# A change to a kernel

A Trainium2 kernel in Tile. Each change is traced through the code before it is run; then its result is given, and at the end why.

## The inputs

From the reference program:

~~~python
D_MODEL = 1024
BATCH = 1
SEQ = 1024
DEPTH = 1
GRID_W = 64
N_Q_HEADS = 8
N_KV_HEADS = 2
HEAD_DIM = 64
ATTN_WIDTH = N_Q_HEADS * HEAD_DIM
KV_WIDTH = N_KV_HEADS * HEAD_DIM
Q_BLOCK = 128
ROPE_THETA = 10000.0
DN_HEADS = 8
DN_HEAD_DIM = 64
DN_WIDTH = DN_HEADS * DN_HEAD_DIM
CONV_WIDTH = 5
CHUNK = 64
N_BRANCHES = 2
N_EXPERTS = 16
CAPACITY_FACTOR = 2
D_EXPERT = 1024
EPS = 1e-6
IN_SPLITS = (ATTN_WIDTH, KV_WIDTH, KV_WIDTH, DN_WIDTH, DN_WIDTH, DN_WIDTH, DN_WIDTH, 2 * DN_HEADS, 2 * DN_HEADS, N_BRANCHES * D_MODEL)
D_IN = sum(IN_SPLITS)
kernel_name = "hybrid_gqa_gdn_ec_moe_block"
_drawn_inputs = setup_inputs
def setup_inputs(seed: int = 0) -> dict:
    key = jax.random.key(seed)
    ks = jax.random.split(key, 24)
    f32 = jnp.float32
    def nrm(k, shape, fan_in):
        return jax.random.normal(k, shape, f32) * (fan_in ** -0.5)
    def gain(k, shape):
        return 1.0 + 0.02 * jax.random.normal(k, shape, f32)
    dt = jnp.exp(jax.random.uniform(ks[11], (DEPTH, 2, DN_HEADS), f32, np.log(1e-3), np.log(1e-1)))
    return {
        'x': jax.random.normal(ks[0], (BATCH, SEQ, D_MODEL), f32),
        'c': jax.random.normal(ks[1], (BATCH, D_MODEL), f32),
        'w_ada': nrm(ks[2], (DEPTH, D_MODEL, 6 * D_MODEL), D_MODEL),
        'b_ada': 0.01 * jax.random.normal(ks[3], (DEPTH, 6 * D_MODEL), f32),
        'norm1_w': gain(ks[4], (DEPTH, D_MODEL)),
        'w_in': nrm(ks[5], (DEPTH, D_MODEL, D_IN), D_MODEL),
        'q_norm_w': gain(ks[6], (DEPTH, HEAD_DIM)),
        'k_norm_w': gain(ks[7], (DEPTH, HEAD_DIM)),
        'conv_w': nrm(ks[8], (DEPTH, CONV_WIDTH, 3 * DN_WIDTH), CONV_WIDTH),
        'a_log': jnp.log(jax.random.uniform(ks[9], (DEPTH, 2, DN_HEADS), f32, 1.0, 16.0)),
        'dt_bias': dt + jnp.log(-jnp.expm1(-dt)),
        'dn_norm_w': gain(ks[10], (DEPTH, DN_HEAD_DIM)),
        'w_attn_up': nrm(ks[12], (DEPTH, ATTN_WIDTH, D_MODEL), ATTN_WIDTH),
        'w_dn_up': nrm(ks[13], (DEPTH, DN_WIDTH, D_MODEL), DN_WIDTH),
        'w_o': nrm(ks[14], (DEPTH, D_MODEL, D_MODEL), D_MODEL),
        'norm2_w': gain(ks[15], (DEPTH, D_MODEL)),
        'w_router': nrm(ks[16], (DEPTH, D_MODEL, N_EXPERTS), D_MODEL),
        'w_gate': nrm(ks[17], (DEPTH, N_EXPERTS, D_MODEL, D_EXPERT), D_MODEL),
        'w_up': nrm(ks[18], (DEPTH, N_EXPERTS, D_MODEL, D_EXPERT), D_MODEL),
        'w_down': nrm(ks[19], (DEPTH, N_EXPERTS, D_EXPERT, D_MODEL), D_EXPERT),
    }
def setup_inputs(seed=0):
    import zlib
    import numpy as np
    out = dict(_drawn_inputs(seed))
    spreads = {}
    factors = {'b_ada': 3.378,
     'norm1_w': 3.487,
     'q_norm_w': 8.0,
     'k_norm_w': 8.0,
     'dn_norm_w': 5.019,
     'norm2_w': 2.842}
    for name, (base, spread) in spreads.items():
        noise = np.random.default_rng([zlib.crc32(name.encode()), seed]).standard_normal(out[name].shape)
        drawn = base * np.exp(spread * noise) if base else spread * noise
        out[name] = __import__('jax').numpy.asarray(drawn.astype(out[name].dtype))
    for name, factor in factors.items():
        out[name] = (out[name] * factor).astype(out[name].dtype)
    return out
~~~

## The kernel

This version passes the check below. Parts that the changes do not touch are left out, as marked.

~~~python
from contextlib import ExitStack
import numpy as np
import concourse.bass as bass
import concourse.tile as tile
from concourse import mybir
F = mybir.dt.float32
R = mybir.dt.float32r
I32 = mybir.dt.int32
U32 = mybir.dt.uint32
BF = mybir.dt.bfloat16
AF = mybir.ActivationFunctionType
OP = mybir.AluOpType
AX = mybir.AxisListType
PSUM = bass.MemoryType.PSUM
DRAM = bass.MemoryType.DRAM
D = 1024
S = 1024
NT = 8
C_Q, C_K, C_V, C_DQ, C_DK, C_DV, C_DZ, C_BA, C_G = 0, 512, 640, 768, 1280, 1792, 2304, 2816, 2848
EPS = 1e-6
NEXP = 16
CAP = 128
INV = 8
NGA = 5
QKV = 0, 2, 4
DLY = 3
# ... lines 27 to 33 stand in the diff
PLACE = {4: (0, 0), 5: (0, 64), 6: (1, 0), 7: (0, 0)}
JOINS = 5, 7
RING = ['wraw', 'wraw', 'wh', 'wh', 'wl', 'g7', 'g8', 'g3', 'g4', 'g5', 'g6', 'g17', 'g18', 'g12', 'g11', 'g9', 'g10', 'g13', 'e0', 'e1', 'e2', 'hTh4', 'hTh5', 'g1', 'g2', 'g14', 'g15', 'wl', 'g16', 'hTl5', 'g0']
SETS = [('hTh0', 'hTl0'), ('hTh1', 'hTl1'), ('hTh2', 'hTl2'), ('hTh3', 'hTl3')]
EARLY = {1: 4, 2: 3, 5: 4}
FIRST = ((C_BA, 32), (C_DK, 128), (C_DV, 128))
# ... lines 40 to 42 left out
    same = (a // 64) == (b // 64)
# ... lines 44 to 72 left out
class K:
# ... lines 74 to 77 left out
    def pool(self, st, name, bufs=1, space=None, side=None):
        kw = dict(name=name, bufs=bufs)
        if space is not None:
            kw["space"] = space
        if side is not None:
            kw["side"] = side
        if space is not DRAM:
            kw["reuse_waits"] = "tile"
        return st.enter_context(self.tc.tile_pool(**kw))
# ... lines 87 to 97 left out
        for _ in range(3):
# ... lines 99 to 114 left out
    def split(self, pool, src, shape, tag, bufs=None):
        nc = self.nc
        hi = pool.tile(shape, R, name=tag + "h", tag=tag + "h", bufs=bufs)
        lo = pool.tile(shape, R, name=tag + "l", tag=tag + "l", bufs=bufs)
# ... lines 119 to 123 left out
    def setup(self):
# ... lines 125 to 133 left out
        self.ones = cp.tile([128, 128], F, name="ones")
        nc.vector.memset(self.ones, 1.0)
        self.one = cp.tile([128, 1], R, name="one")
        nc.scalar.copy(self.one, self.ones[:, 0:1])
        i = self.i
        rows = cp.tile([128, 128], F, name="rows")
# ... lines 140 to 146 left out
        self.rows = rows
    def start(self):
        nc, i = self.nc, self.i
        with ExitStack() as st:
            pp = self.pa
            xp = self.pool(st, "xload", bufs=3)
            wp = self.pool(st, "adaw", bufs=3)
# ... lines 154 to 160 left out
            for k in range(8):
                wt = wp.tile([128, 2, 8, 128], F, name="wt", bufs=3)
                for s in range(2):
                    c0 = s * D + k * 128
# ... lines 165 to 172 left out
            prow = pp.tile([128, 128], F, name="tr", bufs=2)
# ... lines 174 to 177 left out
            cs = self.cp.tile([128, 8], F, name="cs")
# ... lines 179 to 197 left out
                    pt = pp.tile([128, 4, 128], F, name="tr", bufs=2)
# ... lines 199 to 201 left out
            pj = [self.pair(), self.pair(), [pp.tile([128, 512], F, name="dn", bufs=2) for _ in range(2)]]
            self.hTh, self.hTl = [], []
            def mods(k):
                wt = wts[k]
                acc = wp.tile([128, 2, 128], F, name="acc", bufs=2)
                nc.vector.tensor_scalar(acc, wt[:, :, 0], cs[:, 0:1], None, op0=OP.mult)
                for kk in range(1, 7):
                    nc.vector.scalar_tensor_tensor(acc, wt[:, :, kk], cs[:, kk:kk + 1], acc, op0=OP.mult, op1=OP.add)
                pm = pp.tile([128, 2], F, name="tr", bufs=2)
                for s in range(2):
                    nc.tensor.matmul(pm[:, s:s + 1], wt[:, s, 7], cs[:, 7:8], start=True, stop=False,
                                     skip_group_check=True)
                    nc.tensor.matmul(pm[:, s:s + 1], acc[:, s], self.ones[:, 0:1], start=False, stop=True,
                                     skip_group_check=True)
                mod = sp.tile([128, 2], F, name="mod", bufs=8)
                nc.vector.tensor_add(mod, pm, colt[:, 16 + k:32:8])
                g1 = sp.tile([128, 1], F, name="g1", bufs=8)
                nc.vector.scalar_tensor_tensor(g1, mod[:, 1:2], 1.0, colt[:, 8 + k:9 + k], op0=OP.add, op1=OP.mult)
                return mod, g1
            m = [mods(k) for k in range(2)]
            for k in range(8):
                mod, g1 = m[k]
                hi = self.hp.tile([128, S], R, name=f"hTh{k}")
                lo = self.hp.tile([128, S], R, name=f"hTl{k}")
                nc.scalar.activation(hi, xt[:, k], AF.Identity, bias=mod[:, 0:1], scale=g1)
                h = xp.tile([128, S], F, name="x", bufs=8)
                nc.scalar.activation(h, xt[:, k], AF.Identity, bias=mod[:, 0:1], scale=g1)
                nc.vector.tensor_sub(lo, h, hi.bitcast(F))
                self.hTh.append(hi)
                self.hTl.append(lo)
                if k + 2 < 8:
                    m.append(mods(k + 2))
                for (wh, wl, n), ps in zip(first, pj):
                    self.proj_k(ps, wh, wl, n, k)
            return pj
    def proj_load(self, col, n=128, pool=None, queue=None):
        nc = self.nc
        pool = pool or self.wp
        raw = pool.tile([128, 8, n], F, name="wraw", bufs=2)
        (queue or nc.gpsimd).dma_start(raw[:, :, :n], self.i["w_in"][0, :, col:col + n].rearrange("(k p) c -> p k c", p=128))
        wh = pool.tile([128, 8, n], R, name="wh", bufs=2)
# ... lines 243 to 248 stand in the diff
            for q in range(2):
                self.nc.tensor.matmul(ps[q][:n], w[:, k, :n], x[k][:, q * 512:(q + 1) * 512],
                                      start=(k == 0 and w is wh and x is self.hTh), stop=(k == 7 and w is wl))
    def proj_ahead(self, col):
        self.ahead[col] = self.proj_load(col)
    def proj(self, col, n=128):
        wh, wl = self.ahead.pop(col, None) or self.proj_load(col, n)
        ps = self.pair()
        for k in range(8):
            self.proj_k(ps, wh, wl, n, k)
        return ps
    def dn_group(self, kind, p, ps=None):
        nc, sp = self.nc, self.ap
        col = {"q": C_DQ, "k": C_DK, "v": C_DV}[kind] + p * 128
        g = {"q": 0, "k": 4, "v": 8}[kind] + p
        ps = ps or self.proj(col)
# ... lines 265 to 271 left out
        for t in range(1, 5):
            nc.vector.scalar_tensor_tensor(y, xc[:, t:t + S], w(t), y, op0=OP.mult, op1=OP.add)
        th = sp.tile([128, S], F, name="th", bufs=1)
        nc.scalar.activation(th, y, AF.Tanh, scale=0.5)
        nc.vector.scalar_tensor_tensor(y, th, 1.0, y, op0=OP.add, op1=OP.mult)
        if kind != "v":
            yv = y.rearrange("p (n x c) -> p n x c", x=2, c=64)
            kv = self.kq[p].rearrange("p (n x) s c -> p n x s c", x=2)
            for x in range(2):
                pos = x if kind == "k" else 1 - x
                nc.scalar.copy(kv[:, :, x, pos, :], yv[:, :, x, :])
# ... lines 283 to 286 left out
            pt = self.pa.tile([128, 4, 128], F, name="tr", bufs=2)
# ... lines 288 to 308 left out
        if kind == "k":
# ... lines 310 to 312 left out
            vs = sp.tile([128, 16], F, name="vs", bufs=4)
            nc.vector.scalar_tensor_tensor(vs, r, 0.5, sk, op0=OP.mult, op1=OP.mult)
            self.vs[p] = vs
    def dn_gates(self, ps):
# ... lines 317 to 320 left out
        pt = self.pa.tile([128, NT, 32], F, name="tr", bufs=2)
# ... lines 322 to 354 left out
        gs = self.fp.tile([128, 2, NT, 2, 8], R, name="gs", tag="y", bufs=2)
# ... lines 356 to 360 left out
        eg = sp.tile([128, NT, 2, 16], F, name="eg", tag="sq", bufs=1)
# ... lines 362 to 365 left out
            pe = self.pa.tile([128, NT, 2, 8], F, name="tr", bufs=2)
# ... lines 367 to 370 left out
            pg = self.pa.tile([128, NT, 2, 4], F, name="tr", bufs=2)
# ... lines 372 to 377 left out
        pd = self.pa.tile([128, NT, 2, 8], F, name="tr", bufs=2)
# ... lines 379 to 386 left out
        for d, turn in ((0, lambda a: a), (1, rev1)):
            nc.scalar.copy(gls[:, :, d * 4:d * 4 + 4], turn(gl[:, :, d * 4:d * 4 + 4]))
        egs = self.ab.tile([128, 2, 16, 8], F, name="egs")
        ev = eg.rearrange("p j x e -> p (j x) e")
        for x in range(2):
            for s in range(2):
                lo, hi = (slice(64 * y, 64 * y + 64) for y in ((x + s) % 2, (1 - x + s) % 2))
                nc.scalar.copy(egs[lo, s, x::2, :], ev[lo, x::2, 0:8])
                nc.scalar.copy(egs[hi, s, x::2, :], rev1(ev[hi, 1 - x::2, 8:16]))
        self.egs, self.gls, self.dk = egs, gls, dk
    def dn_scalars(self):
# ... lines 398 to 411 left out
        for x in range(2):
            rows = slice(64 * x, 64 * x + 64)
# ... lines 414 to 426 left out
    def dn_tile(self, j):
        nc, sp = self.nc, self.ap
        pgs = [self.pa.tile([128, 2, 4, 64], F, name="dn", bufs=2) for _ in range(2)]
        for h in range(8):
            p, hp = divmod(h, 2)
            hb = 64 * hp
            for x in range(2):
                kk = self.kq[p][hb:hb + 64, 2 * j + x, x, :]
                qq = self.kq[p][hb:hb + 64, 2 * j + x, 1 - x, :]
                for s, rhs in enumerate((kk, qq)):
                    nc.tensor.matmul(pgs[hp][64 * x:64 * x + 64, s, p, :], kk, rhs, start=True, stop=True,
                                     skip_group_check=True)
        nat = lambda t: t.rearrange("p (q e c) -> p e q c", e=2, c=64)
        for d in range(2):
            inc = (self.LE, self.GE)[d][:, None, 0:64].to_broadcast([128, 8, 64])
            pD = self.pa.tile([128, 512], F, name="tr", bufs=2)
# ... lines 443 to 449 left out
            at = sp.tile([128, 512], F, name="at", bufs=2)
# ... lines 451 to 457 left out
            for x in range(2):
                n = 2 * j + x
                rows = lambda b, e: nn[64 * x + 32 * b:64 * x + 32 * b + 32].rearrange(
# ... lines 461 to 468 left out
    def dn_invert(self, pool, parts):
        nc = self.nc
        nbs, ws, tmps = self.nb, [], []
        for d in range(2):
# ... lines 473 to 477 left out
            ws.append(w)
            tmps.append(pool.tile([128, 2, 32, 32], F, name=f"wtmp{d}"))
        total, cost = sum(q * (32 - q) + 60 for q in range(1, 32)), 0
        for q in range(1, 32):
            sub = []
            with self.tc.manual_schedule(engines={mybir.EngineType.DVE}):
                for d, (nb, w, tmp) in enumerate(zip(nbs, ws, tmps)):
                    j = 32 - q if d == 0 else q - 1
                    rows = slice(0, j) if d == 0 else slice(j + 1, 32)
                    cols = slice(j, 32) if d == 0 else slice(0, j + 1)
                    shp = [128, 2, rows.stop - rows.start, cols.stop - cols.start]
                    t = tmp[:, :, rows, cols]
                    nc.vector.tensor_mul(t, nb[:, :, rows, j:j + 1].to_broadcast(shp),
                                         w[:, :, j:j + 1, cols].to_broadcast(shp))
                    sub.append((w[:, :, rows, cols], t))
# ... lines 493 to 495 left out
            if cost >= total / parts:
                cost -= total / parts
                yield
        for d in range(2):
            nc.sync.dma_start(self.w_d[d], ws[d].rearrange("p b s c -> p (b s c)"))
            nc.scalar.copy(tmps[d][:, 0], ws[d][:, d].rearrange("p s c -> p c s"))
            nc.scalar.dma_start(self.wt_d[d], tmps[d][:, 0].rearrange("p c s -> p (c s)"))
# ... lines 503 to 509 stand in the diff
        self.pt = self.misc.tile([128, 8, 32], F, name="pt")
        t = u("g2", (128, 2, 8, 64), name="W")
        self.W = [t[:, x] for x in range(2)]
        nc.gpsimd.memset(t, 0.0)
        self.Ot = [u(f"g{3 + k}", (128, 2, 512), name="O") for k in range(4)]
        self.kv = [u(f"g{7 + k}", (128, 2, 512), name="kv") for k in range(2)]
        self.sa = u("g9", (128, 2, 8, 64), name="sa")
        self.kqs = [u(f"g{10 + d}", (128, 2, 4, 128), name="kqs") for d in range(2)]
        t = [u(f"g{12 + k}", (128, 2, 8, 64), name="st") for k in range(4)]
        self.X, self.tq, self.mw2 = t[0][:, 0], t[0][:, 1], t[1][:, 0].rearrange("p h c -> p (h c)")
        self.va, self.vb, self.sg = t[1][:, 1], t[2][:, 0], t[2][:, 1]
# ... lines 521 to 527 stand in the diff
    def scan_load(self, t):
        nc = self.nc
        w = self.W[t % 2]
        nf, at, kv = self.nf, self.sa[:, t % 2], self.kv[t % 2]
        kq, quads = [], []
        ns = (t, 15 - t)
        for d, n in enumerate(ns):
            x = n % 2
            src = self.w_d[d].rearrange("(n h) (b s c) -> n b s h c", h=8, b=2, s=32)
            nsrc = self.n_d[d, n].rearrange("h s c -> s h c")
            for b in range(2):
                nc.sync.dma_start(w[64 * x + 32 * b:64 * x + 32 * b + 32, :, b * 32:b * 32 + 32], src[n, b])
            f, o = slice(64 * x + 32 * d, 64 * x + 32 * d + 32), slice(64 * x + 32 - 32 * d, 64 * x + 64 - 32 * d)
            nc.sync.dma_start(nf[f], nsrc)
            nc.sync.dma_start(self.wt[f], self.wt_d[d].rearrange("(n h) (c s) -> n c h s", h=8, s=32)[n])
            quads.append((f, o, slice(32 * d, 32 * d + 32), slice(32 - 32 * d, 64 - 32 * d)))
        for d, n in enumerate(ns):
            r = slice(64 * (n % 2), 64 * (n % 2) + 64)
            k = self.kqs[d][:, t % 2]
            nc.sync.dma_start(k, self.kq_d[n])
            kq.append(k)
            nc.sync.dma_start(kv[r], self.kv_d[n // 2, r])
            nc.sync.dma_start(at[r].rearrange("p h c -> p (h c)"), self.a_d[d, n // 2, r])
        return w, at, kv, kq, nf, quads
    def scan_merge(self, ops):
        nc = self.nc
        w, nf, quads = ops[0], ops[4], ops[5]
        wt, pt = self.wt, self.pt
        pq = self.pa.tile([128, 8, 32], F, name="tr", bufs=2)
        for h in range(8):
            for f, o, cf, co in quads:
                nc.tensor.matmul(pq[o, h], nf[f, h], wt[f, h], start=True, stop=True, skip_group_check=True)
        for f, o, cf, co in quads:
            nc.scalar.activation(pt[o], pq[o], AF.Copy, scale=-1.0)
        yield
        pr = self.pa.tile([128, 8, 32], F, name="tr", bufs=2)
        for h in range(8):
            for f, o, cf, co in quads:
                nc.tensor.matmul(pr[f, h], pt[o, h], w[o, h, co], start=True, stop=True, skip_group_check=True)
        for f, o, cf, co in quads:
            nc.scalar.copy(w[f, :, co], pr[f])
    def scan_step(self, t, ops):
        nc = self.nc
        w, at, kv, kq = ops[:4]
        ns = (t, 15 - t)
        rs = [slice(64 * (n % 2), 64 * (n % 2) + 64) for n in ns]
# ... lines 574 to 589 stand in the diff
        yield
        pv = self.pa.tile([128, 8, 64], F, name="dn", bufs=2)
        for h in range(8):
            for r in rs:
                nc.tensor.matmul(pv[r, h], w[r, h], x[r, h], start=True, stop=True, skip_group_check=True)
        va = self.va
        vb = self.vb
        bs = lambda s: self.bs[:, t, s, :].unsqueeze(2).to_broadcast([128, 8, 64])
# ... lines 598 to 600 left out
        yield
        if t < 15:
            sg = self.sg
            nc.vector.tensor_mul(sg, self.Sc, self.gls[:, t].unsqueeze(2).to_broadcast([128, 8, 64]))
            pu = [self.pa.tile([128, 4, 64], F, name=n, bufs=2) for n in ("dn", "tr")]
            for h in range(8):
                hr = slice(64 * (h % 2), 64 * (h % 2) + 64)
                for d, r in enumerate(rs):
                    nc.tensor.matmul(pu[d][hr, h // 2], kv[r, 0, h * 64:h * 64 + 64], vb[r, h],
# ... lines 610 to 618 stand in the diff
                nc.tensor.matmul(po[os[d], h], at[rs[d], h], va[rs[d], h], start=True, stop=True,
                                 skip_group_check=True)
        nc.vector.tensor_add(ot, tq, po)
    def scan_post(self, m):
        nc = self.nc
        o = self.O(m)
        sq, pool = self.osq, self.misc
        zt = self.zt.rearrange("p (g t) -> p g t", g=4)
        ns = sorted((m, 15 - m), key=lambda n: 1 - n % 2)
        for b, n in enumerate(ns):
# ... lines 629 to 634 stand in the diff
        nc.vector.tensor_scalar(ss, ss, 1.0 / 64, None, op0=OP.mult)
        nc.vector.scalar_tensor_tensor(v, self.ssqs[:, m], 64 * EPS, ss, op0=OP.mult, op1=OP.add)
        r = self.rsqrt(pool, v, 8, "ro")
        on = self.on
        nc.vector.tensor_mul(on, o, r.unsqueeze(2).to_broadcast([128, 8, 64]))
        yield
        pt = self.pa.tile([128, 4, 128], F, name="tr", bufs=2)
        for p in range(4):
            self.transpose(pt[:, p], on[:, 2 * p:2 * p + 2].rearrange("p h c -> p (h c)"))
        dn = self.dnf.rearrange("p (g t) -> p g t", g=4)
        nc.vector.scalar_tensor_tensor(dn, pt, self.colt[:, 92:93], zt, op0=OP.mult, op1=OP.mult)
        for b, n in enumerate(ns):
            nc.sync.dma_start(self.dn_d[:, :, n * 64:n * 64 + 64].rearrange("g p t -> p g t"),
                              dn[:, :, 64 * b:64 * b + 64])
    def rope_weights(self):
        nc, i = self.nc, self.i
        self.rw = self.misc.tile([128, 2, 2, 64], F, name="rw")
        for m, nm in enumerate("qk"):
            w = i[nm + "_norm_w"]
            nc.sync.dma_start(self.rw[:, m, 0], w.to_broadcast([128, 64]))
            wv = w.rearrange("o (a s f) -> o a s f", a=2, s=2)
            tv = self.rw[:, m, 1].rearrange("p (a s f) -> p a s f", a=2, s=2)
            for s in range(2):
                nc.sync.dma_start(tv[:, :, s], wv[:, :, 1 - s].to_broadcast([128, 2, 16]))
        nc.vector.tensor_scalar(self.rw[:, 0], self.rw[:, 0], 0.125, None, op0=OP.mult)
    def attn_prep(self, j, wk, psp):
        nc = self.nc
        sl = slice(j * 128, (j + 1) * 128)
        raw = wk.tile([128, 6, 128], F, name="qraw", bufs=1)
        nc.sync.dma_start(raw, self.qkv_d[:, :, sl].rearrange("g p t -> p g t"))
        rp = wk.tile([128, 2, 64], F, name="rp", bufs=1)
        nc.sync.dma_start(rp.rearrange("p a c -> p (a c)"), self.rope_d[:, j * 128:(j + 1) * 128])
        yield
        tab = wk.tile([128, 2, 2, 64], F, name="tab", bufs=1)
        for m in range(2):
            nc.gpsimd.tensor_mul(tab[:, m], rp, self.rw[:, m])
        pq = psp.tile([128, 512], F, name="tr", bufs=2)
        for g in range(4):
            self.transpose(pq[:, g * 128:(g + 1) * 128], raw[:, g])
        pk = psp.tile([128, 256], F, name="tr", bufs=2)
# ... lines 675 to 692 stand in the diff
            sv = tab[:, m, 1].rearrange("p (a s f) -> p a s f", a=2, s=2)
# ... lines 694 to 712 stand in the diff
            for h in range(4):
                src = hl[:, b * 4 + h].rearrange("p s c -> p (s c)") if b < 2 else \
                    kk[:, h // 2, h % 2].rearrange("p t c -> p (t c)")
                self.transpose(pt[:, h], src)
            t = wk.tile([128, 4, 128], R, name="qst", bufs=2)
# ... lines 718 to 720 left out
    def attn_load(self, bp):
        nc = self.nc
        self.kT = [bp.tile([128, 2, S], R, name=f"kT{a}") for a in range(2)]
        self.qTs = [bp.tile([128, 512], R, name=f"qT{n}") for n in range(2)]
        self.vS = bp.tile([128, NT, 2, 128], R, name="vS")
        self.rv = self.misc.tile([128, 8, NT], F, name="rv")
        nc.sync.dma_start(self.kT[0].bitcast(F), self.kT_d[0:2].rearrange("h p t -> p h t"))
        for n in range(2):
            nc.sync.dma_start(self.qTs[n].bitcast(F), self.qT_d[0, :, n * 512:(n + 1) * 512])
        nc.sync.dma_start(self.vS.bitcast(F), self.vS_d.rearrange("j p (a c) -> p j a c", a=2))
        nc.sync.dma_start(self.kT[1].bitcast(F), self.kT_d[2:4].rearrange("h p t -> p h t"))
    def attn_setup(self):
        self.aP = [self.unit(g, (128, 2, 512), R, name="aP") for g in ("g17", "g18", "g12")]
# ... lines 734 to 736 left out
    def attn_sums(self, g):
# ... lines 738 to 741 left out
        ps = self.pa.tile([128, 512], F, name="dn", bufs=2)
# ... lines 743 to 746 left out
        hi, lo = self.hTh[4 + g], self.hTl[4 + g]
        eng = nc.gpsimd if g < 3 else nc.vector
        for q in range(2):
            qs = slice(q * 512, (q + 1) * 512)
# ... lines 751 to 757 left out
    def attn_scores(self, h, half, i):
# ... lines 759 to 763 left out
        ps = self.pa.tile([128, 2, 512], F, name="pj", bufs=2)
        for s in range(2):
            for kh in range(2):
                nc.tensor.matmul(ps[:, kh], qT[:, i * 128:(i + 1) * 128],
                                 self.kT[a][:, s, kh * 512:(kh + 1) * 512], start=(s == 0), stop=(s == 1),
                                 skip_group_check=True)
        m = self.misc.tile([128, 1], F, name="am", bufs=4)
        ps = ps.rearrange("p a k -> p (a k)")
        nc.vector.reduce_max(m, ps, axis=AX.X, negate=True)
        p = self.unit(("wraw", "wraw", "wh", "wh", "wl", "wl", "g7", "g8")[half * 4 + i], name="ap")
        nc.scalar.activation(p, ps, AF.Exp, bias=m, scale=1.0, accum_out=self.rv[:, h, half * 4 + i:half * 4 + i + 1])
        return p
    def attn_values(self, h, half, ps4, c, po):
        nc = self.nc
        pt = self.pa.tile([128, 4, 128], F, name=PT[c % len(PT)], bufs=2)
# ... lines 779 to 785 left out
        yield
# ... lines 787 to 789 left out
    def attn_out(self, h, half, po):
        b = 64 * (h % 2)
        r, o = slice(b, b + 64), slice(64 - b, 128 - b)
        q = slice(half * 512, (half + 1) * 512)
        t = self.ans[h // 2 % 2]
        self.nc.scalar.copy(t[r, q], po[o])
        self.nc.vector.tensor_add(t[r, q], t[r, q], po[r])
    def mod_tiles(self, mw, macc):
        self.mw, self.macc = mw, macc
    def mods(self, g0, g1):
# ... lines 800 to 805 stand in the diff
            row, q = divmod(g, 2)
            return row, slice(q * 512, (q + 1) * 512), 2 * D + row * D + q * 512
        g, k = divmod(n - DLY, 8)
        if k == 7 and g >= g0:
# ... lines 810 to 820 stand in the diff
            nc.sync.dma_start(self.mod_d[row:row + 1, qs], mb)
        if n < 8 * g1:
            g, k = divmod(n, 8)
            c0 = place(g)[2]
            w, acc = self.mw[n % len(self.mw)], self.macc[:, g % 2]
            nc.sync.dma_start(w, i["w_ada"][0, k * 128:(k + 1) * 128, c0:c0 + 512])
            if k:
# ... lines 828 to 901 stand in the diff
        with ExitStack() as stm:
            self.ab = self.pool(self.root, "ab")
            dnp = self.pool(stm, "dn_d", space=DRAM)
            self.kq_d = dnp.tile([16, 128, 4, 128], F, name="kq_d")
            self.kv_d = dnp.tile([NT, 128, 2, 512], F, name="kv_d")
            self.qT_d = dnp.tile([8, 128, S], F, name="qT_d")
            self.kT_d = dnp.tile([4, 128, S], F, name="kT_d")
            self.vS_d = dnp.tile([NT, 128, 256], F, name="vS_d")
            self.rv_d = dnp.tile([8, S], F, name="rv_d")
            self.mod_d = dnp.tile([4, D], F, name="mod_d")
# ... lines 912 to 924 left out
            self.hp = self.pool(self.root, "hT", side="right")
            self.wp = self.pool(self.root, "win", side="right")
            self.pa = self.pool(self.root, "pa", space=PSUM)
            self.ahead = {}
            self.lo = nc.vector
            first = self.start()
            self.fp = self.pool(self.root, "fill")
# ... lines 932 to 934 left out
            self.mod_tiles([nbp.tile([128, 512], F, name=f"mw{n}") for n in range(MWB)],
                           nbp.tile([128, 2, 512], F, name="macc"))
            mods = self.mods(0, MODG)
# ... lines 938 to 940 left out
            with ExitStack() as st2:
                self.ap = self.pool(st2, "dnprep", side="right")
                self.kq = [self.ap.tile([128, 16, 2, 64], F, name=f"kq{p}") for p in range(4)]
# ... lines 944 to 950 left out
                for p in range(4):
                    for kind in "kvq":
                        self.dn_group(kind, p, {("k", 0): first[1], ("v", 0): first[2]}.get((kind, p)))
                        mod(MODS[0])
# ... lines 955 to 965 left out
            with ExitStack() as st2:
                fills = [(self.qkv_group, C_Q, g) for g in range(3, 6)]
                fills += [(self.gate_group, C_G, g) for g in range(NGA)]
                iv = self.pool(st2, "invert", side="right")
                inv = self.dn_invert(iv, INV)
                for n, (f, c, g) in enumerate(fills):
# ... lines 972 to 975 left out
                    next(inv, None)
                    mod(MODS[1])
                for _ in inv:
                    pass
                mod(1000)
                self.lo = nc.vector
            stn.close()
            self.G = self.pool(self.root, "G")
            self.misc = self.pool(self.root, "misc")
            sta = ExitStack()
            ak = self.pool(sta, "aprep", side="right")
            self.scan_setup()
# ... lines 988 to 994 stand in the diff
            self.naP = 0
            self.attn_setup()
            for u in range(16):
                po = self.pa.tile([128, 512], F, name="tr", bufs=2)
                nxt, vals = [], []
                for i in range(4):
                    for c in (2 * i, 2 * i + 1):
                        if u < 15 and c % 2 == 0:
                            nxt.append(self.attn_scores((u + 1) // 2, (u + 1) % 2, i))
                        vals.append(self.attn_values(u // 2, u % 2, ps4, c, po))
                        next(vals[-1])
                        if len(vals) > 2:
                            next(vals.pop(0), None)
                    if i == 2 and u and u % 4 == 0:
                        self.attn_sums(u // 4 - 1)
                while vals:
                    next(vals.pop(0), None)
                self.attn_out(u // 2, u % 2, po)
                ps4 = nxt
# ... lines 1014 to 1016 left out
            sta.close()
            self.merge()
    def dn_split(self, g):
        nc = self.nc
        hi, lo = self.hTh[g], self.hTl[g]
        for q in range(2):
            qs = slice(q * 512, (q + 1) * 512)
            t = self.dnx[:, q]
            nc.sync.dma_start(t, self.dn_d[g, :, qs])
            nc.scalar.copy(hi[:, qs], t)
            nc.gpsimd.tensor_sub(lo[:, qs], t, hi[:, qs].bitcast(F))
    def qkv_group(self, g):
        nc = self.nc
        ps = self.proj(C_Q + g * 128)
        for q in range(2):
            t = self.fp.tile([128, 512], F, name="y", bufs=2)
            nc.scalar.copy(t, ps[q])
            nc.scalar.dma_start(self.qkv_d[g, :, q * 512:(q + 1) * 512], t)
    def dz_group(self, g):
        nc = self.nc
        ps = self.proj(C_DZ + g * 128)
        for q in range(2):
            th = self.fp.tile([128, 512], F, name="y", bufs=2)
            nc.scalar.activation(th, ps[q], AF.Tanh, scale=0.5)
            nc.vector.scalar_tensor_tensor(th, th, 1.0, ps[q], op0=OP.add, op1=OP.mult)
            nc.sync.dma_start(self.dz_d[g, :, q * 512:(q + 1) * 512], th)
    def late_fill(self):
        nc = self.nc
        late = [(C_DZ, self.dz_d, g) for g in range(4)] + [(C_G, self.gate_d, g) for g in range(NGA, 16)]
        w = self.proj_load(late[0][0] + late[0][2] * 128)
# ... lines 1047 to 1057 stand in the diff
                                         start=(k == 0 and a is wh and x is self.hTh), stop=(k == 7 and a is wl))
                        yield
            for q in range(2):
                th = self.fp.tile([128, 512], F, name="y", bufs=2)
                nc.scalar.activation(th, ps[q], AF.Tanh, scale=0.5)
                if c == C_DZ:
                    nc.vector.scalar_tensor_tensor(th, th, 1.0, ps[q], op0=OP.add, op1=OP.mult)
                (nc.sync if c == C_DZ else nc.scalar).dma_start(dst[g, :, q * 512:(q + 1) * 512], th)
    def gate_group(self, g):
        nc = self.nc
        ps = self.proj(C_G + g * 128)
        for q in range(2):
            th = self.fp.tile([128, 512], F, name="y", bufs=2)
            nc.scalar.activation(th, ps[q], AF.Tanh, scale=0.5)
            nc.scalar.dma_start(self.gate_d[g, :, q * 512:(q + 1) * 512], th)
    def merge(self):
        nc, i, u = self.nc, self.i, self.unit
        self.ring, self.sets, self.split_ahead, self.nsplit = [], [], [], 0
        raws = [u(g, (128, 2, 4, 128), name="uraw") for g in ("g1", "g2")]
        ths = [u(g, (128, 2, 512), name="uth") for g in ("g16", "g0")]
        uws = [u(g, (128, 2, 4, 128), R, name="uw") for g in ("g14", "g15")]
        self.choice_setup()
        self.m = [[u(g, (128, 2, 512), name="m") for g in gs]
                  for gs in (("g3", "g4", "g5", "g6"), ("g17", "g18", "g12", "g11"))]
        wor = [u(g, name="wor") for g in ("wraw", "wraw", "wh", "wh", "wl", "wl", "g7", "g8")]
        self.hi = self.hTh[0:4] + self.hTl[0:4]
        self.lo_ = [u(g, dt=R, name="wol") for g in ("g9", "g10", "g13", "e0", "e1", "e2")] + self.hTh[4:6]
        order = [(1, 0)] + [t for g in range(1, 8) for t in ((1, g), (0, g - 1))] + [(0, 7)]
        for n, (x, g) in enumerate(order):
            raw = raws[n // 2 % 2][:, n % 2]
            src = i["w_dn_up"] if x else i["w_attn_up"]
            nc.sync.dma_start(raw, src[0, :, g * 128:(g + 1) * 128].rearrange("(k p) c -> p k c", p=128))
            wh, wl = (uws[n % 2][:, y] for y in range(2))
            nc.scalar.copy(wh, raw)
            nc.vector.tensor_sub(wl, raw, wh.bitcast(F))
            hi, lo = (t[0:4] if x else t[4:8] for t in (self.hTh, self.hTl))
            pss = self.pair()
            for q, ps in enumerate(pss):
                qs = slice(q * 512, (q + 1) * 512)
# ... lines 1097 to 1122 left out
    def w_o(self):
        nc, i, u, wk = self.nc, self.i, self.unit, self.ep
        self.mhl = [[u(g, (128, 8, 128), R, name="mhl") for g in gs] for gs in (("g1", "g2"), ("g14", "g15"))]
        for ps, _ in self.wo_tile(0):
# ... lines 1127 to 1133 left out
        for t, row in ((sh2, 1), (g2, 2), (self.gt2, 3)):
# ... lines 1135 to 1140 left out
        rows = wk.tile([24, 128], F, name="rrows", bufs=1)
        for r, src in enumerate((self.mod_d[1:2], self.mod_d[2:3], i["norm2_w"])):
            nc.sync.dma_start(rows[r * 8:r * 8 + 8], src.rearrange("o (k p) -> (o k) p", p=128))
        pc = self.pa.tile([128, 128], F, name="tr", bufs=2)
# ... lines 1145 to 1148 left out
        pr = self.pa.tile([128, NEXP], F, name="tr", bufs=2)
# ... lines 1150 to 1177 left out
    def wo_tile(self, j):
# ... lines 1179 to 1185 left out
        pq = self.pair()
        steps = [(k, qs) for k in range(8) for qs in ((0, 1),)] if j < 7 else [(k, (q,)) for q in range(2) for k in range(8)]
        for s, (k, qs) in enumerate(steps):
# ... lines 1189 to 1193 left out
    def wo_post(self, j, pq, g2, sh2, wr, rc, wk):
# ... lines 1195 to 1198 left out
        for q in range(2):
            qs = slice(q * 512, (q + 1) * 512)
            nc.vector.tensor_add(x[:, qs], x[:, qs], pq[q])
            pt = self.pa.tile([128, 4, 128], F, name="dn", bufs=2)
# ... lines 1203 to 1213 left out
        pl = self.pa.tile([128, NEXP], F, name="tr", bufs=2)
# ... lines 1215 to 1220 left out
        s = wk.tile([128, 1], F, name="rs", bufs=2)
# ... lines 1222 to 1224 left out
        pa = self.pa.tile([128, 128], F, name="tr", bufs=2)
# ... lines 1226 to 1243 left out
    def choice_setup(self):
# ... lines 1245 to 1253 left out
        self.slot = cp.tile([128, NT, NEXP], F, name="slot")
# ... lines 1255 to 1289 left out
    def sort_tile(self, t, pool, n):
# ... lines 1291 to 1293 left out
        src = self.sc[:n + 32, t]
# ... lines 1295 to 1315 left out
        x, _ = self.sort_tile(0, pool, NEXP)
# ... lines 1317 to 1334 left out
        pt = self.pa.tile([128, NEXP], F, name="tr", bufs=2)
# ... lines 1336 to 1340 left out
        pn = self.pa.tile([128, NEXP], F, name="tr", bufs=2)
        for j in range(NT):
            nc.tensor.matmul(pn, self.tri[:, 1], m[:, j, 0], start=(j == 0), stop=(j == NT - 1))
        pp = self.pa.tile([128, NT, 2, NEXP], F, name="dn", bufs=2)
# ... lines 1345 to 1366 left out
        pt = self.pa.tile([128, 4, 128], F, name="dn", bufs=2)
# ... lines 1368 to 1382 left out
        raw = self.unit(place, name="er")
# ... lines 1384 to 1391 left out
        raw, (hi, lo) = self.ring[n].rearrange("p (k c) -> p k c", k=2), self.sets[n % len(SETS)]
# ... lines 1393 to 1402 left out
        def weights(after=None):
# ... lines 1404 to 1408 left out
            pt = self.pa.tile([128, 4, 128], F, name="dn", bufs=2)
# ... lines 1410 to 1447 left out
            py = [self.pa.tile([128, 512], F, name="tr", bufs=2) for _ in range(2)]
# ... lines 1449 to 1474 left out
def kernel(**inputs):
# ... lines 1476 to 1484 left out
    for name, a in zip(("masks", "rope"), shape_constants()):
        arrays[f"const_{name}_dram"] = a
        consts.append(nc.dram_tensor(f"const_{name}_dram", a.shape, F, kind="ExternalInput").ap())
# ... lines 1488 to 1492 left out
~~~

## The check

Each version is built for the chip and then run in the instruction-level simulator with its race detector on. The run must end, and the outputs must be finite and agree with the reference within bounds. A version can fail by a data race, a semaphore race, a deadlock, NaN or inf, wrong values, a read of memory that it has not written, or a refusal by the build. The simulator fills memory that was never written with NaN and refuses most reads of bytes that still belong to an earlier tile. Tile gives a tile its slot at its first write; tiles of one tag take their slots in the order in which the code first writes them, while other ready work may be reordered; a deadlock over slots is found when the kernel is built.

## Change 1, to the kernel above

~~~diff
--- before.py
+++ after.py
@@ -27,7 +27,7 @@
 MWB = 3
 MODG = 5
 MODS = 2, 2, 2
-FILL = 12, 10, 8, 8, 48
+FILL = 8, 10, 10, 10, 48
 END = 6, 6, 6, 6
 POSTS = 0.2, 0.5
 PT = "dn", "tr", "dn"
@@ -243,6 +243,16 @@
         wl = pool.tile([128, 8, n], R, name="wl", bufs=2)
         nc.scalar.copy(wh[:, :, :n], raw[:, :, :n])
         self.lo.tensor_sub(wl[:, :, :n], raw[:, :, :n], wh[:, :, :n].bitcast(F))
+        return wh, wl
+    def raw_load(self, col):
+        raw = self.wp.tile([128, 8, 128], F, name="wraw", bufs=2)
+        self.nc.gpsimd.dma_start(raw, self.i["w_in"][0, :, col:col + 128].rearrange("(k p) c -> p k c", p=128))
+        return raw
+    def raw_split(self, raw):
+        wh = self.wp.tile([128, 8, 128], R, name="wh", bufs=2)
+        wl = self.wp.tile([128, 8, 128], R, name="wl", bufs=2)
+        self.nc.scalar.copy(wh, raw)
+        self.lo.tensor_sub(wl, raw, wh.bitcast(F))
         return wh, wl
     def proj_k(self, ps, wh, wl, n, k):
         for w, x in ((wh, self.hTh), (wh, self.hTl), (wl, self.hTh)):
@@ -503,7 +513,7 @@
         yield
     def scan_setup(self):
         nc, u = self.nc, self.unit
-        self.St = u("g0", (128, 2, 4, 128), name="St")
+        self.mb = u("g0", (128, 2, 512), name="mb")[0:1, 0]
         t = u("g1", name="Sc")
         self.Sc = t[:, 0:512].rearrange("p (h c) -> p h c", c=64)
         self.nf, self.wt = (t[:, x:x + 256].rearrange("p (h c) -> p h c", c=32) for x in (512, 768))
@@ -521,7 +531,6 @@
         self.osq, self.on = t[3][:, 0], t[3][:, 1]
         t = u("g16", (128, 2, 512), name="dz")
         self.dnf, self.zt = t[:, 0], t[:, 1]
-        nc.vector.memset(self.St, 0.0)
         nc.vector.memset(self.Sc, 0.0)
     def O(self, s):
         return self.Ot[s // 2][:, s % 2].rearrange("p (h c) -> p h c", c=64)
@@ -574,16 +583,19 @@
         os = [slice(64 - 64 * (n % 2), 128 - 64 * (n % 2)) for n in ns]
         x = self.X
         tq = self.tq
-        pk = [self.pa.tile([128, 8, 64], F, name="dn", bufs=2) for _ in range(2)]
-        for y, rows in zip(pk, (rs, os)):
+        pk = [self.pa.tile([128, 2, 4, 64], F, name="dn", bufs=2) for _ in range(2)]
+        for s, rows in enumerate((rs, os)):
             for p in range(4):
-                for d, r in enumerate(rows):
-                    nc.tensor.matmul(y[r, 2 * p:2 * p + 2, :].rearrange("p h c -> p (h c)"), kq[d][:, p, r],
-                                     self.St[:, d, p, :], start=True, stop=True, skip_group_check=True)
-        eg = lambda s: self.egs[:, s, t].unsqueeze(2).to_broadcast([128, 8, 64])
-        nc.vector.tensor_mul(x, pk[0], eg(0))
-        nc.vector.tensor_sub(x, kv[:, 1].rearrange("p (h c) -> p h c", c=64), x)
-        nc.vector.tensor_mul(tq, pk[1], eg(1))
+                for d, hp in ((0, 0), (1, 1), (1, 0), (0, 1)):
+                    hr, r = slice(64 * hp, 64 * hp + 64), rows[d]
+                    nc.tensor.matmul(pk[hp][r, s, p], kq[d][hr, p, r], self.Sc[hr, d * 4 + p],
+                                     start=True, stop=True, skip_group_check=True)
+        for s, y in enumerate((x, tq)):
+            for hp in range(2):
+                nc.vector.tensor_mul(y[:, hp::2], pk[hp][:, s],
+                                     self.egs[:, s, t, hp::2].unsqueeze(2).to_broadcast([128, 4, 64]))
+            if s == 0:
+                nc.vector.tensor_sub(x, kv[:, 1].rearrange("p (h c) -> p h c", c=64), x)
         ot = self.O(min(t, 15 - t))
         if t > 7:
             nc.vector.tensor_add(tq, tq, ot)
@@ -610,9 +622,6 @@
                                      start=True, stop=True, skip_group_check=True)
             for d in range(2):
                 nc.vector.tensor_add(self.Sc[:, d * 4:d * 4 + 4], sg[:, d * 4:d * 4 + 4], pu[d])
-                for hp in range(2):
-                    hr = slice(64 * hp, 64 * hp + 64)
-                    nc.scalar.copy(self.St[hr, d, :, hr], self.Sc[hr, d * 4:d * 4 + 4])
         po = self.pa.tile([128, 8, 64], F, name="dn", bufs=2)
         for h in range(8):
             for d in range(2):
@@ -629,6 +638,7 @@
             nc.sync.dma_start(zt[:, :, 64 * b:64 * b + 64],
                               self.dz_d[:, :, n * 64:n * 64 + 64].rearrange("g p t -> p g t"))
         nc.scalar.activation(sq, o, AF.Square)
+        yield
         ss = pool.tile([128, 8], F, name="oss", bufs=2)
         nc.vector.tensor_reduce(ss, sq, axis=AX.X, op=OP.add)
         v = pool.tile([128, 8], F, name="ov", bufs=2)
@@ -675,18 +685,28 @@
         for g in range(2):
             self.transpose(pk[:, g * 128:(g + 1) * 128], raw[:, 4 + g])
         sq = wk.tile([128, 640], F, name="asq", bufs=1)
+        xq = wk.tile([128, 8, 64], F, name="xnq", bufs=1)
+        xk = wk.tile([128, 2, 64], F, name="xnk", bufs=1)
+        vv = pk[:, 128:256].rearrange("p (a c) -> p a c", c=64)
+        vs = wk.tile([128, 2, 2, 64], R, name="vst", bufs=1)
+        nc.scalar.copy(xq.rearrange("p h c -> p (h c)"), pq)
         nc.scalar.activation(sq[:, 0:512], pq, AF.Square)
+        nc.scalar.copy(vs[:, :, 0], vv)
+        nc.scalar.copy(xk.rearrange("p h c -> p (h c)"), pk[:, 0:128])
         nc.scalar.activation(sq[:, 512:640], pk[:, 0:128], AF.Square)
+        nc.vector.tensor_sub(vs[:, :, 1], vv, vs[:, :, 0].bitcast(F))
+        nc.sync.dma_start(self.vS_d[j], vs.rearrange("p a s c -> p (a s c)").bitcast(F))
+        yield
         ss = wk.tile([128, 10], F, name="ass", bufs=2)
         nc.vector.tensor_reduce(ss, sq.rearrange("p (h c) -> p h c", c=64), axis=AX.X, op=OP.add)
         nc.vector.tensor_scalar(ss, ss, 1.0 / 64, EPS, op0=OP.mult, op1=OP.add)
         r = self.rsqrt(wk, ss, 10, "ra")
+        yield
         rot = sq.rearrange("p (h c) -> p h c", c=64)
-        for nm, src, h0, nh in (("q", pq, 0, 8), ("k", pk, 8, 2)):
+        turned = []
+        for nm, xn, h0, nh in (("q", xq, 0, 8), ("k", xk, 8, 2)):
             m = 0 if nm == "q" else 1
-            xn = wk.tile([128, nh, 64], F, name="xn" + nm, bufs=1)
-            nc.vector.tensor_mul(xn, src[:, 0:nh * 64].rearrange("p (h c) -> p h c", c=64),
-                                 r[:, h0:h0 + nh].unsqueeze(2).to_broadcast([128, nh, 64]))
+            nc.vector.tensor_mul(xn, xn, r[:, h0:h0 + nh].unsqueeze(2).to_broadcast([128, nh, 64]))
             t2 = wk.tile([128, nh, 64], F, name="t2" + nm, bufs=1)
             xv = xn.rearrange("p h (a s f) -> p h a s f", a=2, s=2)
             tv = t2.rearrange("p h (a s f) -> p h a s f", a=2, s=2)
@@ -694,19 +714,18 @@
             for s in range(2):
                 nc.vector.tensor_mul(tv[:, :, :, s], xv[:, :, :, 1 - s],
                                      sv[:, None, :, s].to_broadcast([128, nh, 2, 16]))
+            turned.append((m, xn, t2, h0, nh))
+        yield
+        for m, xn, t2, h0, nh in turned:
             nc.vector.tensor_mul(xn, xn, tab[:, m, 0:1, :].to_broadcast([128, nh, 64]))
             nc.vector.tensor_add(rot[:, h0:h0 + nh], xn, t2)
         hl = wk.tile([128, 10, 2, 64], F, name="hl", bufs=1)
         nc.scalar.copy(hl[:, :, 0].bitcast(R), rot)
+        yield
         nc.vector.tensor_sub(hl[:, :, 1], rot, hl[:, :, 0])
         kk = wk.tile([128, 2, 2, 2, 64], F, name="kk", bufs=1)
-        nc.gpsimd.tensor_copy(kk[:, :, :, 0], hl[:, 8:10])
-        nc.gpsimd.tensor_copy(kk[:, :, :, 1], hl[:, 8:10])
-        vv = pk[:, 128:256].rearrange("p (a c) -> p a c", c=64)
-        vs = wk.tile([128, 2, 2, 64], R, name="vst", bufs=1)
-        nc.scalar.copy(vs[:, :, 0], vv)
-        nc.vector.tensor_sub(vs[:, :, 1], vv, vs[:, :, 0].bitcast(F))
-        nc.sync.dma_start(self.vS_d[j], vs.rearrange("p a s c -> p (a s c)").bitcast(F))
+        for c in range(2):
+            nc.scalar.copy(kk[:, :, :, c], hl[:, 8:10])
         for b in range(3):
             yield
             pt = psp.tile([128, 4, 128], F, name="tr", bufs=2)
@@ -800,6 +819,44 @@
         for n in range(8 * g0, 8 * g1 + DLY):
             self.mod_step(n, g0, g1)
             yield True
+    def mod_place(self, g):
+        row, q = divmod(g, 2)
+        return row, slice(q * 512, (q + 1) * 512), 2 * D + row * D + q * 512
+    def mods_late(self, g0, g1):
+        nc, i = self.nc, self.i
+        done = None
+        for n0 in range(8 * g0, 8 * g1, len(self.mw)):
+            ns = range(n0, min(n0 + len(self.mw), 8 * g1))
+            for n in ns:
+                g, k = divmod(n, 8)
+                c0 = self.mod_place(g)[2]
+                nc.sync.dma_start(self.mw[n - n0], i["w_ada"][0, k * 128:(k + 1) * 128, c0:c0 + 512])
+                if k == 7:
+                    nc.sync.dma_start(self.mb, i["b_ada"][:, c0:c0 + 512])
+            yield True
+            if done is not None:
+                self.mod_sum(done)
+                done = None
+            for n in ns:
+                yield True
+                g, k = divmod(n, 8)
+                acc = self.macc[:, g % 2]
+                if k:
+                    nc.vector.scalar_tensor_tensor(acc, self.mw[n - n0], self.cs[:, k:k + 1], acc, op0=OP.mult, op1=OP.add)
+                else:
+                    nc.vector.tensor_scalar(acc, self.mw[n - n0], self.cs[:, 0:1], None, op0=OP.mult)
+                if k == 7:
+                    done = g
+            yield True
+        if done is not None:
+            self.mod_sum(done)
+    def mod_sum(self, g):
+        nc = self.nc
+        row, qs, _ = self.mod_place(g)
+        ps = self.pa.tile([128, 512], F, name="tr", bufs=2)
+        nc.tensor.matmul(ps[0:1], self.ones[:, 0:1], self.macc[:, g % 2], start=True, stop=True)
+        nc.vector.tensor_add(self.mb, self.mb, ps[0:1])
+        nc.sync.dma_start(self.mod_d[row:row + 1, qs], self.mb)
     def mod_step(self, n, g0, g1):
         nc, i = self.nc, self.i
         def place(g):
@@ -810,11 +867,7 @@
             row, qs, c0 = place(g)
             ps = self.pa.tile([128, 512], F, name="tr", bufs=2)
             acc = self.macc[:, g % 2]
-            hi, lo = (self.fp.tile([128, 512], R, name="y", bufs=2) for _ in range(2))
-            nc.scalar.copy(hi, acc)
-            nc.gpsimd.tensor_sub(lo, acc, hi.bitcast(F))
-            for s, t in enumerate((hi, lo)):
-                nc.tensor.matmul(ps[0:1], self.one, t, start=(s == 0), stop=(s == 1))
+            nc.tensor.matmul(ps[0:1], self.ones[:, 0:1], acc, start=True, stop=True)
             mb = self.fp.tile([128, 512], F, name="y", bufs=2)[0:1]
             nc.sync.dma_start(mb, i["b_ada"][:, c0:c0 + 512])
             nc.vector.tensor_add(mb, mb, ps[0:1])
@@ -828,74 +881,58 @@
                 nc.vector.scalar_tensor_tensor(acc, w, self.cs[:, k:k + 1], acc, op0=OP.mult, op1=OP.add)
             else:
                 nc.vector.tensor_scalar(acc, w, self.cs[:, 0:1], None, op0=OP.mult)
-    @staticmethod
-    def in_turn(gs):
-        for g in gs:
-            yield from g
-            yield
     def scan(self, late, ak, sta):
         behind = []
         def fill(n):
             for _ in range(n):
                 next(late, None)
-        def some(n):
-            for _ in range(n):
-                if behind:
-                    g = behind.pop(0)
-                    if next(g, 0) is None:
-                        behind.append(g)
-        def begin(g):
-            if next(g, 0) is None:
-                behind.append(g)
-        cur = iter(())
-        ops = self.scan_load(0)
-        prep = self.attn_prep(0, ak, self.pa)
-        next(prep)
-        fill(FILL[4])
-        for _ in self.scan_merge(ops):
-            fill(6)
-        for t in range(16):
-            nxt = self.scan_load(t + 1) if t < 15 else None
-            step = self.scan_step(t, ops)
-            next(step)
-            merge = self.scan_merge(nxt) if nxt else iter(())
-            for _ in cur:
-                pass
-            if prep:
-                cur = prep
-                begin(prep)
-            prep = self.attn_prep(t + 1, ak, self.pa) if t < 7 else None
-            if prep:
-                next(prep)
-            fill(FILL[0])
-            next(merge, None)
-            next(step)
-            fill(FILL[1])
-            some(1)
-            next(step, None)
-            next(merge, None)
-            fill(FILL[2])
-            some(1)
-            fill(FILL[3])
-            if t > 7:
-                begin(self.scan_post(15 - t))
-            some(2)
-            if t == 8:
-                while behind:
-                    some(1)
-                sta.close()
-                self.attn_load(self.pool(sta, "attn", side="right"))
-            ops = nxt
-            for _ in range(MODS[2]):
-                next(self.more, None)
+        def slot():
+            for g in behind[:]:
+                if next(g, 0) == 0:
+                    behind.remove(g)
+        ET = mybir.EngineType
+        with self.tc.manual_schedule(engines={ET.DVE, ET.PE, ET.Activation, ET.SP}):
+            ops = self.scan_load(0)
+            behind.append(self.attn_prep(0, ak, self.pa))
+            slot()
+            fill(FILL[4])
+            for _ in self.scan_merge(ops):
+                fill(6)
+            for t in range(16):
+                nxt = self.scan_load(t + 1) if t < 15 else None
+                step = self.scan_step(t, ops)
+                merge = self.scan_merge(nxt) if nxt else iter(())
+                next(step)
+                slot()
+                fill(FILL[0])
+                next(merge, None)
+                next(step)
+                slot()
+                fill(FILL[1])
+                next(step, None)
+                next(merge, None)
+                if t > 7:
+                    behind.append(self.scan_post(15 - t))
+                slot()
+                fill(FILL[2])
+                slot()
+                fill(FILL[3])
+                if t < 7:
+                    behind.append(self.attn_prep(t + 1, ak, self.pa))
+                elif t == 7:
+                    behind.append(self.mods_late(MODG, 8))
+                slot()
+                if t == 8:
+                    sta.close()
+                    self.attn_load(self.pool(sta, "attn", side="right"))
+                ops = nxt
+            while behind:
+                slot()
         ps4 = []
         for i in range(4):
             fill(END[i])
             ps4.append(self.attn_scores(0, 0, i))
-            some(1)
         fill(10000)
-        while behind:
-            some(1)
         return ps4
     def mixer(self):
         nc, i = self.nc, self.i
@@ -988,7 +1025,6 @@
             self.rope_weights()
             t = self.unit("g17", (128, 2, 512), name="mw")
             self.mod_tiles([t[:, 0], t[:, 1], self.mw2], self.unit("g18", (128, 2, 512), name="macc"))
-            self.more = self.mods(MODG, 8)
             late = self.late_fill()
             next(late)
             ps4 = self.scan(late, ak, sta)
@@ -1047,11 +1083,13 @@
         for n, (c, dst, g) in enumerate(late):
             wh, wl = w
             if n + 1 < len(late):
-                w = self.proj_load(late[n + 1][0] + late[n + 1][2] * 128)
+                raw = self.raw_load(late[n + 1][0] + late[n + 1][2] * 128)
             if n == 0:
                 yield
             ps = self.pair()
             for k in range(8):
+                if k == 4 and n + 1 < len(late):
+                    w = self.raw_split(raw)
                 for a, x in ((wh, self.hTh), (wh, self.hTl), (wl, self.hTh)):
                     for q in range(2):
                         nc.tensor.matmul(ps[q], a[:, k], x[k][:, q * 512:(q + 1) * 512],
~~~

### Trace

1. Hunks in order.
- `FILL`: new counts of `late` steps.
- `raw_load`/`raw_split`: tags `wraw`, `wh`, `wl` in `self.wp`, bufs 2.
- `scan_setup`: `St` goes; unit `g0` becomes `self.mb`, partition 0, 512 fp32. The `St` memset goes.
- `scan_step`: `pk` becomes two `dn` tiles [128,2,4,64]; 64-row matmuls read `Sc` directly; the copies to `St` go.
- `scan_post`: one extra yield.
- `attn_prep`: `xq`, `xk`, `vs` evacuated early; four more yields; `kk` copies move to ScalarE.
- `mods_late`, `mod_sum`: new; use `mw` (3 buffers), `macc`, `mb`, PSUM tag `tr`.
- `mod_step`: one fp32 matmul replaces the hi/lo pair.
- `scan`: `slot()` advances all generators; the loop sits in `manual_schedule` on DVE, PE, ACT, SP.
- `mixer`: `self.more` goes.
- `late_fill`: load early, split at k == 4.

2. Values of `pk`. The old `St[hr, d, p, hr]` held `Sc[hr, d*4+p]` block-diagonally, so old output column block hp of pair p was `kq[d][hr,p,r].T @ Sc[hr,d*4+p]`, head 2p+hp. The new matmul computes the same product into `pk[hp][r, s, p]`, and `y[:, hp::2]` index p is head 2p+hp, matched by `egs[:, s, t, hp::2]`. At t=0, `rs` = rows 0:64 and 64:128, and `os` is the complement, so all 128 partitions are written for both s. `Sc` keeps its memset. The values agree.

3. PSUM banks of `pk`. 2·4·64·4 = 2048 bytes, one bank each. The Trainium skill, PSUM — Partial Sum Buffer, warns that different row tiles must not write one bank together. Row tile hp writes only `pk[hp]`, so rows 0:64 and 64:128 use separate banks. Each matmul has `start=True, stop=True`, so the cleared bits harm nothing. `lhsT` and `rhs` both start at partition 64·hp, as a row tile needs. A remaining question is a neighbour across tiles: the later `pv` reuses a `dn` slot only after the DVE reads release it.

4. `dn` slots in the fixed order. Both `pk` are read inside the first `next(step)`. `pv` is written in the second segment; its readers lie in left-out lines before the yield. `pu[0]` is read before `po` is allocated. Can program order deadlock? Only if a tile's reader is emitted after a tile two allocations later is first written. No `dn` tile is shown crossing a yield.

5. `tr` slots. `pq` of `scan_merge` is copied before its yield. In `attn_prep`, `pq` and `pk` are fully read (`xq`, `sq`, `vs`, `xk`, `tensor_sub`) before the new yield, and later segments use `xq`/`xk` only. `mod_sum` reads `ps` at once. The `pt` readers are left out after `t = wk.tile(... "qst")`; the yield stands at the top of the b loop, so they share the segment. ScalarE and DVE reading `vv` in one bank are two engines on one tile, which Tile serialises.

6. Overlap of `attn_prep` generators with bufs=1. Yields: load, evacuate, rsqrt, turn, `hl` copy, then three in the b loop: 8 yields, 9 calls. Each t has 5 slots. prep(0) gets call 1 before the loop, calls 2–6 at t=0, and 7, 8, 9 in slots 1–3 of t=1. prep(1) is appended before slot 5 of t=0 (call 1: `qraw`, `rp`), gets calls 2–6 at t=1, then 7–9 at t=2. prep(0) read `raw` and `rp` in call 2, so the new loads are free.
- prep(1) call 2 (t=1 slot 1) writes `tab`, `asq`, `xnq`, `xnk`, `vst`. prep(0) last read `tab` and `xn` in call 5, and `rot` (= `sq`) in call 6 at t=0 slot 5.
- prep(1) writes `hl` in call 5 (t=1 slot 4); prep(0) last reads `hl` for b=1 in call 8 (slot 2).
- prep(1) writes `kk` in call 6 (slot 5); prep(0) reads it in call 9 (slot 3).
Every old reader precedes the new writer.

7. Closing `sta`. prep(7) is appended at t=6 slot 5, runs calls 2–6 at t=7 and 7–9 in slots 1–3 of t=8. It ends before `sta.close()` at the end of t=8, so `qT_d`, `kT_d`, `vS_d` are written before `attn_load` reads them. Closing and opening a pool inside `manual_schedule` is new; the Trainium skill does not say whether the builder allows it, and the verdict does not rest on it.

8. `scan_post`. It is appended before slot 3, after `tensor_add(ot, tq, po)` of step t > 7 wrote `O(15-t)`. Its 3 calls fall in slots 3, 4 and 5, so `osq`, `on`, `zt` and `dnf` are done before the next post.

9. Does `dz_d` exist in time? Each late group has 8·3·2 = 48 yields. The 4 dz groups need about 193 steps. Before the loop there are 48 + 6, plus 38 per t, giving 54 + 8·38 = 358 by t=8. The fifteen groups need 720; the loop gives 54 + 608 = 662, and the `END` fills and `fill(10000)` take the rest.

10. `raw_split` slots. `wh`/`wl` have 2 slots. The split for group n+1 at k=4 needs group n−1 released, and its matmuls are all emitted earlier. `wh, wl = w` is bound at the top of the group, so rebinding `w` leaves group n intact. `wraw` for n+1 follows the split of n−1.

11. `mods_late(5, 8)`. n0 = 40, 43, …, 61: eight batches of three, 5 yields each, 40 in all. Call 1 is t=7 slot 5; t=8..15 give 40 more calls, and the 41st runs the final `mod_sum(7)`.
- Batch 46–48: `mb` is loaded for g=5 (n=47), and `done=5`. n=48 starts `macc[:,0]`, while g=5 lives in `macc[:,1]`.
- Batch 49: `mod_sum(5)` adds into `mb` and stores row 2, columns 512:1024.
- Batch 55–57: `mb` is reloaded for g=6; n=56 overwrites `macc[:,1]` after `mod_sum(5)` read it. `mod_sum(6)` runs at batch 58.
- Batch 61–63: `mb` is loaded for g=7, after the store for g=6 was traced, so Tile orders the write after that read.
Each `mw` buffer is loaded and read inside its own batch. `mb` is first written by DMA on partition 0 before any read. `c0` equals `place`.

12. The fp32 matmul `ones[:,0:1]` × `acc` has both operands fp32 in SBUF, N=512, one bank, M=1. `self.one` stays written and unused here. `mod_d` is complete before `w_o`. `attn_setup` takes `g17`/`g18` after `scan` returns, when `mods_late` is done. The ScalarE `kk` copies read `hl[:, 8:10]` [128,2,2,64] after both halves are written. `attn_scores` writes `wraw` units only after the manual block, where Tile schedules freely.

13. No fault is established. The riskiest new access is the write of `hl` and `kk` (bufs=1) under a fixed issue order, closed by the slot count in step 6. Next come the 64-row matmuls, closed by `pk[hp]` giving each row tile its own bank. Residual risk lies in left-out lines and the pool change inside `manual_schedule`. The forecast is a pass.

Verdict before the run: it passes the check (chance of passing: 62 in 100).

### Result

The version passed the check.

## Why change 1 passed

A near version failed with a data race:

~~~text
PsumBankConflict: PSUM bank conflict (core 0): PE WRITE(dn_3714) and the earlier PE WRITE(dn_3714) both use PSUM bank 6, partitions 0-31, and nothing orders them: the earlier instruction is PE instruction #1745 and engine PE is only synchronized with PE instructions through #1722. PSUM collision: two Tensor Engine matmuls from different row tiles (stationary operands at SBUF partitions 0 and 64, tiling mode 64x64) write the same PSUM bank quadrant (partitions 0-63 and 0-63) without ordering. The PE array runs different row tiles of one tiling mode concurrently; on trn2 this is NRT error 1004 (PSUM_COLLISION) at 4 or more fp32 columns per matmul and silently wrong sums at 1-2 columns.
[cut]
~~~

From that version to this one:

~~~diff
--- before.py
+++ after.py
@@ -584,16 +584,17 @@
         x = self.X
         tq = self.tq
-        pk = [self.pa.tile([128, 8, 64], F, name="dn", bufs=2) for _ in range(2)]
-        for y, rows in zip(pk, (rs, os)):
+        pk = [self.pa.tile([128, 2, 4, 64], F, name="dn", bufs=2) for _ in range(2)]
+        for s, rows in enumerate((rs, os)):
             for p in range(4):
-                for turn in ((0, 1), (1, 0)):
-                    for d, hp in enumerate(turn):
-                        hr, r = slice(64 * hp, 64 * hp + 64), rows[d]
-                        nc.tensor.matmul(y[r, 2 * p + hp], kq[d][hr, p, r], self.Sc[hr, d * 4 + p],
-                                         start=True, stop=True, skip_group_check=True)
-        eg = lambda s: self.egs[:, s, t].unsqueeze(2).to_broadcast([128, 8, 64])
-        nc.vector.tensor_mul(x, pk[0], eg(0))
-        nc.vector.tensor_sub(x, kv[:, 1].rearrange("p (h c) -> p h c", c=64), x)
-        nc.vector.tensor_mul(tq, pk[1], eg(1))
+                for d, hp in ((0, 0), (1, 1), (1, 0), (0, 1)):
+                    hr, r = slice(64 * hp, 64 * hp + 64), rows[d]
+                    nc.tensor.matmul(pk[hp][r, s, p], kq[d][hr, p, r], self.Sc[hr, d * 4 + p],
+                                     start=True, stop=True, skip_group_check=True)
+        for s, y in enumerate((x, tq)):
+            for hp in range(2):
+                nc.vector.tensor_mul(y[:, hp::2], pk[hp][:, s],
+                                     self.egs[:, s, t, hp::2].unsqueeze(2).to_broadcast([128, 4, 64]))
+            if s == 0:
+                nc.vector.tensor_sub(x, kv[:, 1].rearrange("p (h c) -> p h c", c=64), x)
         ot = self.O(min(t, 15 - t))
         if t > 7:
~~~

The change could most easily have broken at the `pk` matmuls of `scan_step`. With `St` gone, each one contracts over 64 rows, `hr = slice(64 * hp, 64 * hp + 64)`, so hp = 0 and hp = 1 are different row tiles. The old matmul read `kq[d][:, p, r]`, all 128 rows, so it used a single row tile.

The deciding rule comes from the message and from the Trainium skill, PSUM — Partial Sum Buffer: two matmuls from different row tiles of one tiling mode must not write one bank and quadrant unordered. The page's vendor quote is stricter and forbids the whole bank; its measurement and the message speak of the quadrant.

The destination `pk[hp][r, s, p]` meets both forms. Each `pk` tile holds 2·4·64·4 = 2048 bytes, one bank, and receives one row tile only.

The near version wrote `y[r, 2 * p + hp]`. For one `d`, the turns `(0, 1)` and `(1, 0)` send hp = 0 and hp = 1 to the same tile and the same partitions `rows[d]`. This matches the message: stationary operands at partitions 0 and 64, both writing partitions 0-63. `dn_3714` is likely one of those `pk` tiles. At 64 columns per matmul, the message predicts error 1004 on a chip (not run).

The trace in hindsight. Step 3 decided it: "Row tile hp writes only `pk[hp]`". Step 13 ranked this risk second, behind `hl` and `kk`; the near version's failure lies here. The counts hold: 8 yields and 9 calls in step 6, 358, 662 and 720 in step 9, 40 yields and a 41st call in step 11.

Step 4 (readers of `pv`) and step 5 (readers of `pt`) rested on left-out lines. The result settles these for the build and the simulator, and shows that the builder accepts `sta.close()` and the new pool inside `manual_schedule` (step 7). A chip run is not run.

To carry over. When a change splits a 128-row matmul into 64-row matmuls, list for each PSUM tile the start partitions of the stationary operands that write it. Two row tiles of one tiling mode must not write the same partitions of one bank unordered; separate PSUM tiles keep them apart.
